# A change to a kernel

A Trainium2 kernel in Tile. Each change is traced through the code before it is run; then its result is given, and at the end why.

## The inputs

From the reference program:

~~~python
D_MODEL = 2048
BATCH = 1
SEQ = 256
DEPTH = 1
GRID_W = 64
CTX_LEN = 256
EPS = 1e-6
ATT_HEADS = 16
ATT_KV_HEADS = 4
ATT_GROUP = ATT_HEADS // ATT_KV_HEADS
ATT_HEAD_DIM = 128
ATT_WIDTH = ATT_HEADS * ATT_HEAD_DIM
ATT_KV_WIDTH = ATT_KV_HEADS * ATT_HEAD_DIM
WINDOW = 128
Q_BLOCK = 128
ROPE_BASE = 10000.0
HG_HEADS = 16
HG_EXPAND = 128
HG_HEAD_V = 128
HG_FDIM = HG_HEADS * HG_EXPAND
HG_VDIM = HG_HEADS * HG_HEAD_V
CHUNK = 64
LB_REST_INIT = 1.5
N_BRANCH = 2
OFF_ATT_Q = 0
OFF_ATT_K = OFF_ATT_Q + ATT_WIDTH
OFF_ATT_V = OFF_ATT_K + ATT_KV_WIDTH
OFF_ATT_G = OFF_ATT_V + ATT_KV_WIDTH
OFF_HG_Q = OFF_ATT_G + ATT_WIDTH
OFF_HG_FF = OFF_HG_Q + HG_FDIM
OFF_HG_FB = OFF_HG_FF + HG_FDIM
OFF_HG_I = OFF_HG_FB + HG_FDIM
OFF_HG_G = OFF_HG_I + HG_VDIM
OFF_MERGE = OFF_HG_G + HG_VDIM
IN_COLS = OFF_MERGE + N_BRANCH * D_MODEL
kernel_name = 'hybrid_hgrn2_swa_sink_block'
_drawn_inputs = setup_inputs
def setup_inputs(seed: int = 0) -> dict:
    key = jax.random.key(seed)
    ks = jax.random.split(key, 17)
    f32 = jnp.float32
    nrm = lambda k, shape: jax.random.normal(k, shape, dtype=f32)
    return {
        'x': nrm(ks[0], (BATCH, SEQ, D_MODEL)),
        'c': nrm(ks[1], (BATCH, D_MODEL)),
        'ctx': nrm(ks[2], (BATCH, CTX_LEN, D_MODEL)),
        'c_ctx': nrm(ks[3], (D_MODEL,)),
        'w_ada': nrm(ks[4], (DEPTH, D_MODEL, 3 * D_MODEL)) * (0.5 * D_MODEL ** -0.5),
        'b_ada': nrm(ks[5], (DEPTH, 3 * D_MODEL)) * 0.02,
        'norm_gain': 1.0 + 0.02 * nrm(ks[6], (DEPTH, D_MODEL)),
        'w_in': nrm(ks[7], (DEPTH, D_MODEL, IN_COLS)) * D_MODEL ** -0.5,
        'b_merge': nrm(ks[8], (DEPTH, N_BRANCH, D_MODEL)) * 0.02,
        'lb_logits_fwd': (0.1 * nrm(ks[9], (DEPTH + 1, HG_FDIM))).at[-1].add(LB_REST_INIT),
        'lb_logits_bwd': (0.1 * nrm(ks[10], (DEPTH + 1, HG_FDIM))).at[-1].add(LB_REST_INIT),
        'hgrn_norm_gain': 1.0 + 0.02 * nrm(ks[11], (DEPTH, HG_VDIM)),
        'w_o_hgrn': nrm(ks[12], (DEPTH, HG_VDIM, D_MODEL)) * HG_VDIM ** -0.5,
        'sink_logits': nrm(ks[13], (DEPTH, ATT_HEADS)) * 0.5,
        'w_o_attn': nrm(ks[14], (DEPTH, ATT_WIDTH, D_MODEL)) * ATT_WIDTH ** -0.5,
        'w_out': nrm(ks[15], (DEPTH, D_MODEL, D_MODEL)) * D_MODEL ** -0.5,
        'final_norm_gain': 1.0 + 0.02 * nrm(ks[16], (D_MODEL,)),
    }
def setup_inputs(seed=0):
    import zlib
    import numpy as np
    out = dict(_drawn_inputs(seed))
    spreads = {}
    factors = {'ctx': 6.502,
     'c_ctx': 3.121,
     'b_ada': 5.965,
     'norm_gain': 8.0,
     'b_merge': 21.596,
     'lb_logits_fwd': 2.936,
     'lb_logits_bwd': 2.984,
     'hgrn_norm_gain': 39.943,
     'sink_logits': 8.0,
     'final_norm_gain': 8.418}
    for name, (base, spread) in spreads.items():
        noise = np.random.default_rng([zlib.crc32(name.encode()), seed]).standard_normal(out[name].shape)
        drawn = base * np.exp(spread * noise) if base else spread * noise
        out[name] = jnp.asarray(drawn.astype(out[name].dtype))
    for name, factor in factors.items():
        out[name] = (out[name] * factor).astype(out[name].dtype)
    return out
~~~

## The kernel

This version passes the check below. Parts that the changes do not touch are left out, as marked.

~~~python
from contextlib import ExitStack
import concourse.bass as bass
import concourse.tile as tile
from concourse import mybir
from concourse._compat import with_exitstack
F32 = mybir.dt.float32
F32R = mybir.dt.float32r
U8 = mybir.dt.uint8
AF = mybir.ActivationFunctionType
ALU = mybir.AluOpType
PSUM = bass.MemoryType.PSUM
P = 128
D = 2048
T = 256
KT = D // P
HD = 128
EPS = 1e-6
NEG = -3.0e38
PRIO = 100000
C_Q, C_K, C_V, C_G = 0, 2048, 2560, 3072
C_HQ, C_FF, C_FB, C_HI, C_HG = 5120, 7168, 9216, 11264, 13312
C_MA, C_MB = 15360, 17408
K_ID = 0
K_COS = 128
K_SIN = K_COS + 2 * HD
K_TRI = K_SIN + 2 * HD
K_END = K_TRI + 2 * P
LEVELS = (1, 2, 4, 8, 16)
@with_exitstack
def block_kernel(ctx: ExitStack, tc: tile.TileContext, x, c, cx, c_ctx, w_ada, b_ada, norm_gain, w_in,
# ... lines 31 to 33 left out
    def pl(name, bufs=1, **kw):
        return tc.tile_pool(name=name, bufs=bufs, **kw)
    few = ctx.enter_context(pl("few", side="right"))
    fp = ctx.enter_context(pl("fp", side="right"))
    pad = ctx.enter_context(pl("pad"))
    base = ctx.enter_context(pl("base"))
    wp = ctx.enter_context(pl("wp"))
    pj = ctx.enter_context(pl("pj", 4, space=PSUM))
    ps = ctx.enter_context(pl("ps", 1, space=PSUM))
    dram = ctx.enter_context(pl("dram", space=bass.MemoryType.DRAM))
    def row_bcast(src, n):
        return bass.AP(src.tensor, src.offset, [[0, P], [1, n]])
    def wload(w, row0, nk, col0, ncol, rp=None):
        raw = (rp or wp).tile([P, 1024], F32, tag="raw", name="raw", bufs=8 if rp else 4)
        rv = raw[:, : len(col0) * nk * ncol].rearrange("p (g k c) -> p g k c", g=len(col0), k=nk)
        for g, co in enumerate(col0):
            nc.sync.dma_start(rv[:, g], w[row0: row0 + nk * P, co: co + ncol].rearrange("(k p) c -> p k c", p=P))
        return raw, rv
    def wchunk(w, row0, nk, col0, ncol):
        cl = col0 if isinstance(col0, tuple) else (col0,)
        raw, rv = wload(w, row0, nk, cl, ncol)
        h = wp.tile([P, 1024], F32R, tag="wh", name="wh", bufs=3)
        lo = wp.tile([P, 1024], F32R, tag="wl", name="wl", bufs=3)
# ... lines 57 to 67 left out
    def bank(name="pj"):
        return pj.tile([P, 512], F32, tag="pj", name=name)
    def proj_tok_g(w, col0, src, toks):
        banks = [bank() for _ in toks]
        for k0 in range(0, KT, 2):
            h, lo = wchunk(w, k0 * P, 2, col0, 512)
            for i, t in enumerate(toks):
                for j in range(2):
                    mm3(banks[i], src(k0 + j, t), (h[:, j, :], lo[:, j, :]), k0 + j == 0, k0 + j == KT - 1)
            yield len(toks) * 6 * 512
        return banks
    def result(g):
        while True:
            try:
                next(g)
            except StopIteration as e:
                return e.value
    def proj_tok(*a):
        return result(proj_tok_g(*a))
    def proj_col_chunk(banks, ch, k0, ntok, nk=4, j0=0):
        h, lo = ch
        for i in range(2):
            cs = slice(i * P, (i + 1) * P)
# ... lines 91 to 94 left out
    def proj_col_g(w, col0):
        banks = [bank() for _ in range(2)]
        for k0 in range(0, KT, 4):
            proj_col_chunk(banks, wchunk(w, k0 * P, 4, col0, 256), k0, 512)
            yield 24 * 512
        return banks
    def proj_col_x_g(w, col0):
        banks = [bank() for _ in range(2)]
        for k0 in range(0, KT, 4):
            h, lo = wchunk(w, k0 * P, 4, col0, 256)
            for i in range(2):
                cs_ = slice(i * P, (i + 1) * P)
                for j in range(4):
                    kt = k0 + j
                    def both():
                        pe.matmul(banks[i].rearrange("p (a t) -> p a t", a=2), h[:, j, cs_], xHL[:, :, kt, :T],
                                  start=kt == 0, stop=kt == KT - 1)
                    if kt == 0:
                        both()
                    pe.matmul(banks[i][:, :T], lo[:, j, cs_], xH[:, kt, :T], start=False, stop=False)
                    if kt:
                        both()
            yield 24 * T
        return banks
# ... lines 119 to 123 left out
    cs = few.tile([P, K_END], F32, name="cs")
# ... lines 125 to 129 left out
    xHL = base.tile([P, 2, KT, 512], F32R, tag="xHL", name="xHL")
    xH, xL = xHL[:, 0], xHL[:, 1]
    cols = pad.tile([P, P], F32, name="cols")
    lbc = pad.tile([P, 4, 16], F32, name="lbc")
# ... lines 134 to 137 left out
    def rstd_of(ss, n, rs):
        w = ss.shape[1]
        pool.tensor_scalar(rs, ss, 1.0 / n, EPS, op0=ALU.mult, op1=ALU.add)
        pool.tensor_tensor(rs, rs, mhalf[:, :w], op=ALU.pow)
    def x_st(kt, t):
        sl = slice(t * P, (t + 1) * P)
        return xH[:, kt, sl], xL[:, kt, sl]
    def gate_chunk(acc, g, k0):
        wr = wload(w_ada, k0 * P, 2, (4096 + 512 * g,), 512)[1][:, 0]
        for j in range(2):
            cc = cg[:, k0 + j: k0 + j + 1]
            if k0 + j == 0:
                dve.tensor_scalar(acc, wr[:, j, :], cc, None, op0=ALU.mult)
            else:
                dve.scalar_tensor_tensor(acc, wr[:, j, :], cc, acc, op0=ALU.mult, op1=ALU.add)
    def gate_end(acc, g):
        tq = ps.tile([P, 512], F32, tag="o" if g == 2 else "tp", name="tqg")
        for q in range(4):
            pe.transpose(tq[:, q * P: (q + 1) * P], acc[:, q * P: (q + 1) * P], ident)
        red = pad.tile([P, 4], F32, tag="redg", name="redg")
        dve.tensor_reduce(red, tq.rearrange("p (q k) -> p q k", q=4), mybir.AxisListType.X, ALU.add)
        gv = gcol[:, 4 * g: 4 * g + 4]
        dve.tensor_tensor(gv, red, gv, op=ALU.add)
    def forget(banks, d, h0, F):
        for i in range(2):
            sg = base.tile([P, 512], F32, tag="sm", name="sg", bufs=3)
            act.activation(sg, banks[i], AF.Sigmoid)
            dve.tensor_scalar(F[:, i, :], sg, lbc[:, 2 + d, h0 + i: h0 + i + 1],
                              lbc[:, d, h0 + i: h0 + i + 1], op0=ALU.mult, op1=ALU.add)
# ... lines 167 to 172 stand in the diff
        mod = st.tile([P, 2, KT, 2], F32, name="mod")
        rows = st.tile([48, P], F32, name="rows")
        rows2 = st.tile([80, P], F32, name="rows2")
        crow = st.tile([48, P], F32, name="crow")
        csig = st.tile([32, P], F32, name="csig")
        ssx = st.tile([P, 4], F32, name="ssx")
        ssy = st.tile([P, 4, 4], F32, name="ssy")
        rsx = st.tile([P, 4], F32, name="rsx")
        st.tile([P, 416], F32, name="space")
        X = st.tile([P, 4, D], F32, name="X")
        rv = lambda a: a.rearrange("(r p) -> r p", p=P)
        with tc.high_priority(3 * PRIO):
            for i in range(4):
                nc.sync.dma_start(X[:, i, :], (x if i < 2 else cx)[(i % 2) * P: (i % 2 + 1) * P, :])
            nc.scalar.dma_start(cs[:, :P], cst[:, :P])
            nc.gpsimd.dma_start(crow[0:16, :], c.rearrange("o (r p) -> (o r) p", p=P))
            nc.gpsimd.dma_start(crow[16:32, :], rv(c_ctx))
            nc.gpsimd.dma_start(crow[32:48, :], rv(b_ada[4096:6144]))
            act.activation(csig, crow[:32], AF.Sigmoid)
            dve.tensor_tensor(crow[:32], csig, crow[:32], op=ALU.mult)
            tp = ps.tile([P, 512], F32, tag="tp", name="tp")
            pe.transpose(tp[:, :48], crow, ident[:48, :48])
            dve.tensor_copy(gcol, tp[:, 32:48])
            dve.tensor_copy(cg, tp[:, 0:16])
            pool.memset(cT, 0.0)
            dve.tensor_copy(cT[:, :, 0:2], tp[:, :32].rearrange("p (i k) -> p k i", i=2))
        nc.gpsimd.dma_start(rows[0:32, :], b_ada[0:4096].rearrange("(r p) -> r p", p=P))
        nc.gpsimd.dma_start(rows[32:48, :], rv(norm_gain))
        tp = ps.tile([P, 512], F32, tag="tp", name="tp")
        pe.transpose(tp[:, :48], rows, ident[:48, :48])
        dve.tensor_copy(cols[:, :48], tp[:, :48])
        dve.tensor_scalar(cols[:, 16:32], cols[:, 16:32], 1.0, None, op0=ALU.add)
        dgx = base.tile([P, 512], F32, tag="bb", name="dgx", bufs=2)
        ones = base.tile([P, 512], F32, tag="bb", name="onesx", bufs=2)[:, :P]
        pool.memset(ones, 1.0)
        rsb = fp.tile([P, 2, 512], F32, tag="acc", name="rsb")[:, 0, :]
        def turn_x(i):
            for n in range(4):
                junk = base.tile([P, 512], F32, tag="sm", name="junk", bufs=3)
# ... lines 212 to 231 left out
            pr_ = ps.tile([P, 512], F32, tag="al2", name="prs")
# ... lines 233 to 235 left out
        def modulation(k, n):
            w = n * P
            pa = ps.tile([P, 512], F32, tag="al1", name="pa")
            for k0 in range(0, KT, 4):
                rv_ = st.tile([P, 2, 4, 256], F32, tag="raw", name="raw", bufs=4)[:, :, :, :w]
                for s_ in range(2):
                    src = w_ada[k0 * P: (k0 + 4) * P, s_ * D + k * P: s_ * D + k * P + w]
# ... lines 243 to 247 left out
            part = base.tile([P, 512], F32, tag="bb", name="part", bufs=2)
# ... lines 249 to 254 left out
            tq = ps.tile([P, 512], F32, tag="tp", name="tq")
# ... lines 256 to 269 left out
        def modulate(kt, between=None, behind=None):
            xm = base.tile([P, 512], F32, tag="sm", name="xm", bufs=3)
            with tc.high_priority(2 * PRIO):
                for i, m in enumerate(halves(xm)):
                    xv_ = X[:, 2 * i: 2 * i + 2, kt * P: (kt + 1) * P]
                    ts = slice(i * T, (i + 1) * T)
                    sh = mod[:, 0, kt, i: i + 1]
# ... lines 277 to 280 left out
                for i in range(2):
                    ts = slice(i * T, (i + 1) * T)
                    sh = mod[:, 0, kt, i: i + 1]
# ... lines 284 to 288 left out
            tb = ps.tile([P, 512], F32, tag="tp", name="tp")
# ... lines 290 to 304 left out
        def first_highs(u, n):
            tg, nb = FIRST[u % 3]
            f = [wp.tile([P, 1024], F32R, tag=tg_, name=tg_, bufs=3)[:, : n * 512] for tg_ in ("wh", "wl")]
# ... lines 308 to 316 left out
        def first_pieces(first, u, k, n):
            for kt in range(k, k + n):
                last = kt == KT - 1
                parts = [[], [], []]
                for b in range(3):
                    h, lo = chunks[u][b]
# ... lines 323 to 348 left out
            idle = ps.tile([P, 512], F32, tag="tp", name="idle")
# ... lines 350 to 352 left out
        with tc.manual_schedule(engines={mybir.EngineType.PE, mybir.EngineType.SP}):
# ... lines 354 to 359 left out
        with tc.manual_schedule(engines={mybir.EngineType.PE, mybir.EngineType.SP, mybir.EngineType.Activation,
                                         mybir.EngineType.DVE}):
# ... lines 362 to 371 left out
            rest(16)
            first = [(bank(), bank()), (bank(), bank()),
                     tuple(ps.tile([P, 512], F32, tag=tg, name="pf") for tg in ("o", "al2"))]
            plan = {0: 2, 2: 3, 3: 9}
            for u, (k, n) in enumerate(UNITS):
                lows = first_highs(u, n)
                modulate(k, *lows)
                for kt in range(k + 1, k + n):
                    modulate(kt)
                after = iter(())
                if u + 1 < len(UNITS):
                    after = modulation(*UNITS[u + 1])
                if u == 3:
                    bounds()
                for i, _ in enumerate(first_pieces(first, u, k, n)):
                    take(after, plan.get(i, 0))
# ... lines 388 to 403 stand in the diff
        if late is not None:
            pool.tensor_copy(bb[:, 0:1], late)
        nc.gpsimd.dma_start(bb, row_bcast(b_merge[row: row + 1, n * 512: (n + 1) * 512], 512))
        return bb
    hp = ctx.enter_context(pl("hg", reuse_waits="tile"))
    bH = hp.tile([P, KT, T], F32R, name="bH")
    bL = hp.tile([P, KT, T], F32R, name="bL")
    zero = few.tile([P, 1], F32, name="zero")
    pool.memset(zero, 0.0)
    zeros = zero.to_broadcast([P, T])
    def pair(g, p, grp, F, banks_q):
        h0 = 4 * g + 2 * p
        v, vc, _ = grp
        A = hp.tile([P, 4, 512], F32, tag="A", name="A")
        X2 = hp.tile([P, 2048], F32, tag="X2", name="X2")
        E = X2[:, :1024].rearrange("p (d h t) -> p d h t", d=2, h=2)
        qk = hp.tile([P, 2, 512], F32, tag="qk", name="qk")
        qT, ksum = qk[:, 0, :], qk[:, 1, :]
        Kmt = hp.tile([P, 2, 512], F32, tag="Km", name="Kmt")
        def v3(ap):
            return ap.rearrange("p (h t) -> p h t", h=2)
        for i in range(2):
            pool.memset(E[:, 0, i, T - 1: T], 1.0)
            pool.memset(E[:, 1, i, 0:1], 1.0)
            fa = F[0][:, i, T + 1: 512]
            ea = E[:, 0, i, 0: T - 1]
            rev = lambda a: bass.AP(a.tensor, a.offset + T - 2, [list(a.ap[0]), [-1, T - 1]])
            dve.tensor_tensor_scan(rev(ea), rev(fa), zeros[:, : T - 1], 1.0, ALU.mult, ALU.add)
            dve.tensor_tensor_scan(E[:, 1, i, 1:T], F[1][:, i, T: 511], zeros[:, : T - 1], 1.0, ALU.mult, ALU.add)
        for d in range(2):
            dve.scalar_tensor_tensor(E[:, d], F[d][:, :, T:512], -1.0, E[:, d], op0=ALU.add, op1=ALU.mult)
        for d in range(2):
            act.activation(v3(A[:, 3 * d, :]), F[d][:, :, 0:T], AF.Identity, scale=-1.0, bias=1.0)
        for i in range(2):
            qs = halves_sum(banks_q[i], "sm", 3)
            qi = qT[:, i * T: (i + 1) * T]
            act.activation(qi, qs, AF.Sigmoid)
            dve.tensor_tensor(qi, qi, qs, op=ALU.mult)
# ... lines 442 to 452 left out
        def copies(b):
            for slots, a in ((kslot, 0), (qslot, 1)):
                if b in slots:
                    dst, src = slots[b], mix(a, 3 - 2 * a, 0, 512, b)
# ... lines 457 to 464 left out
        def level(al, c0, b):
            n = 64 if b == 64 else 32
            for a in range(4):
                for g in range(4):
# ... lines 469 to 471 left out
                    if b == 0:
                        ky, mv = ksum[:, s0: s0 + 32], qT[:, t0: t0 + 32]
                    elif b in qslot:
                        ky, mv = cut(kslot[b], s0, 32), cut(qslot[b], t0, n)
                    else:
                        ky = cut(kslot[b], s0, 32)
                        o = o.rearrange("p (n two b) -> p n two b", two=2, b=b)
                        mv = mix(1, 1, t0, n, b)
                    pe.matmul(o, ky, mv, start=True, stop=True, tile_position=(0, 32 * g))
        def keep(al, c0, b):
# ... lines 482 to 487 left out
            src = al[:, c0: c0 + P].rearrange("p (a b) -> p a b", a=4)
# ... lines 489 to 493 left out
        def spread():
            for g in range(4):
                rows = slice(32 * g, 32 * g + 32)
# ... lines 497 to 525 left out
        def al_bank():
            return ps.tile([P, 512], F32, tag=alt(), name="al")
# ... lines 528 to 543 left out
        S = so[:, 0, :].rearrange("p (d h v) -> p d h v", d=2, h=2)
# ... lines 545 to 575 left out
        KT = Kmt[:, 0, :]
# ... lines 577 to 610 left out
        rstd_of(ss, HD, rs)
        for t in range(2):
            for i in range(2):
                dve.scalar_tensor_tensor(ot[:, t, i, :], ob[:, t, i, :], rs[:, 2 * t + i: 2 * t + i + 1],
                                         grp[2][:, t, (2 * p + i) * HD: (2 * p + i + 1) * HD],
                                         op0=ALU.mult, op1=ALU.mult)
        def turned():
            to = ps.tile([P, 2, 2, HD], F32, tag="tp", name="to")
# ... lines 619 to 621 left out
            for i in range(2):
                h = h0 + i
                gc = cols[:, 112 + h: 113 + h]
                tv = to[:, i].rearrange("p t v -> p (t v)")
                act.activation(bH[:, h, :], tv, AF.Copy, scale=gc)
                dve.scalar_tensor_tensor(bL[:, h, :], tv, gc, bH[:, h, :].bitcast(F32), op0=ALU.mult, op1=ALU.subtract)
        done[:] = [turned]
    done = []
    def run(g):
        for _ in g:
            pass
    STEP = 24 * 512
    def weave(g, filler):
        ahead = 0
        for want in g:
            ahead -= want * STEP
            while ahead < 0:
                got = next(filler, None)
                if got is None:
                    break
                ahead += got
        run(filler)
    def alternate(g, filler, n):
        for _ in g:
# ... lines 646 to 667 stand in the diff
                gate_chunk(accT[:, 0, :], g, k0)
                yield
            gate_end(accT[:, 0, :], g)
        yield
        tg = ps.tile([P, 512], F32, tag="tp", name="tgr")
        pe.transpose(tg[:KT, :P], gcol, ident)
        grow_ = base.tile([P, 512], F32, tag="sm", name="grow", bufs=3)
        act.activation(grow_[:KT, :P], tg[:KT, :P], AF.Copy)
# ... lines 676 to 696 stand in the diff
            if count[0] >= 3 * STEP:
# ... lines 698 to 708 stand in the diff
        if bb is None:
            bb = bias_row(row, n)
        for t in range(2):
            dve.tensor_tensor(dst[:, t, :], bm[t], bb, op=ALU.add)
            act.activation(dst[:, t, :], dst[:, t, :], AF.Sigmoid)
    with tc.manual_schedule(engines={mybir.EngineType.PE}):
# ... lines 715 to 730 stand in the diff
        for _ in range(33):
            next(gate)
    def b_st(kt, t):
        sl = slice(t * P, (t + 1) * P)
        return bH[:, kt, sl], bL[:, kt, sl]
    def part_a(n):
# ... lines 737 to 757 stand in the diff
    def gt_tile(j, shape, name):
        po, tg = G_TAGS[j % 2]
        return po.tile(shape, F32, tag=tg, name=name)
    at = hp
    with tc.manual_schedule(engines={mybir.EngineType.PE}):
# ... lines 763 to 790 stand in the diff
                for t in range(2):
                    for j in range(4):
                        pe.transpose(tks[t][:, j * P: (j + 1) * P], kr[:, 2 * z + t, j, :], ident)
                for t in range(2):
                    dst = [X[:, z: 8: 2, t * P: (t + 1) * P] for X in (XH, XL)]
                    split(dst[0], dst[1], tks[t].rearrange("p (j t) -> p j t", j=4))
                yield
        def group_in(j, st):
            bq = yield from proj_tok_g(w_in, C_Q + 512 * j, x_st, range(2))
            def turn_q(t):
                qr = base.tile([P, 4, HD], F32, tag="bb", name="qr", bufs=2)
                rope(qr, bq[t], t)
                yield
                tk = ps.tile([P, 512], F32, tag="o", name="tkq")
                for i in range(4):
                    pe.transpose(tk[:, i * P: (i + 1) * P], qr[:, i, :], ident)
                qh, ql = [X[:, t].rearrange("p h t -> p (h t)") for X in st["q"]]
                with tc.high_priority(2 * PRIO):
                    act.activation(qh, tk, AF.Copy, scale=HD ** -0.5)
                    dve.scalar_tensor_tensor(ql, tk, HD ** -0.5, qh.bitcast(F32), op0=ALU.mult, op1=ALU.subtract)
            turning = [turn_q(t) for t in range(2)]
            next(turning[0])
            st["q"] = [at.tile([P, 2, 4, P], F32R, tag=tg, name="qTa") for tg in Q_TAGS[j % 2]]
            st["g"] = gt_tile(j, [P, 4, T], "ga")
            for hf in range(2):
                bg = proj_col_x_g(w_in, C_G + 512 * j + 256 * hf)
                for k0 in range(0, KT, 4):
                    next(bg)
                    yield
                    if (hf, k0) == (0, 0):
                        next(turning[1])
                    if hf == 0 and k0 in (4, 12):
                        next(turning[k0 // 8], None)
                for i, b in enumerate(result(bg)):
                    gs = halves_sum(b, "bb", 2)
                    gi = st["g"][:, 2 * hf + i, :]
                    act.activation(gi, gs, AF.Sigmoid)
                    dve.tensor_tensor(gi, gi, gs, op=ALU.mult)
        def attend(sts):
# ... lines 830 to 841 left out
                pr = base.tile([P, 512], F32, tag="sm", name="pr", bufs=3)
# ... lines 843 to 853 left out
                tk = ps.tile([P, 4, P], F32, tag="tp", name="tkp")
# ... lines 855 to 863 left out
                br = base.tile([P, 4, P], F32, tag="bb", name="br", bufs=2)
# ... lines 865 to 868 left out
            for n in range(35):
# ... lines 870 to 878 left out
                yield
        def gates_b(n):
            sgb[n] = yield from proj_tok_g(w_in, C_MB + n * 512, x_st, range(2))
        def fill(sts):
            for j in range(1, 4):
                yield from group_in(j, sts[j])
            yield from gates_b(0)
            sg0 = gt_tile(0, [P, 2, 512], "sgb")
            merge_gate(sgb[0], 0, 1, sg0)
            sgb[0] = sg0
            yield from gates_b(1)
        sts = [{} for _ in range(4)]
        alternate(keys(), group_in(0, sts[0]), 4)
        alternate(attend(sts), fill(sts), 1)
    xv = [at.tile([P, D], F32, tag=tg, name="xv") for tg in ("A", "X2")]
    fg = [at.tile([P, 1024], F32, tag=tg, name="fg") for tg in Q_TAGS[0]]
    gt = [at.tile([P, 1024], F32, tag=tg, name="gt") for tg in Q_TAGS[1]]
# ... lines 896 to 898 left out
        nc.gpsimd.dma_start(gt[t], row_bcast(gate_rows[8 * t: 8 * t + 8, :], 1024))
    def part_b(n):
        by = proj_tok(w_oa, n * 512, b_st, range(2))
        for t in range(2):
            yt = base.tile([P, 512], F32, tag="sm", name="yt", bufs=3)
            dve.tensor_tensor(yt, by[t], sgb[n][:, t, :], op=ALU.mult)
            dve.tensor_tensor(y[n][:, t, :], y[n][:, t, :], yt, op=ALU.add)
        tks = [ps.tile([P, 4, P], F32, tag=tg, name="tky") for tg in ("tp", "o")]
        with tc.manual_schedule(engines={mybir.EngineType.PE}):
            for t in range(2):
                for i in range(4):
                    pe.transpose(tks[t][:, i, :], y[n][:, t, i * P: (i + 1) * P], ident)
        for t in range(2):
            ks = slice(4 * n, 4 * n + 4)
            split(XH[:, ks, t * P: (t + 1) * P], XL[:, ks, t * P: (t + 1) * P], tks[t])
    for n in range(4):
# ... lines 915 to 924 stand in the diff
    fin = few.tile([P, 16], F32, name="fin")
    ssf = fin[:, :10].rearrange("p (t n) -> p t n", t=2)
    rsf = fin[:, 10:12]
    def settle(t, bo, c0, width, slot):
        cl = slice(c0, c0 + width)
        ch = slice(c0 % 1024, c0 % 1024 + width)
        ht = base.tile([P, 512], F32, tag="bb", name="ht", bufs=2)[:, :width]
        dve.tensor_tensor(ht, bo, gt[c0 // 1024][:, ch], op=ALU.mult)
        dve.tensor_tensor(xv[t][:, cl], xv[t][:, cl], ht, op=ALU.add)
        sq = base.tile([P, 512], F32, tag="sm", name="fsq", bufs=3)[:, :width]
        act.activation(sq, xv[t][:, cl], AF.Square, accum_out=ssf[:, t, slot: slot + 1])
        dve.tensor_tensor(xv[t][:, cl], xv[t][:, cl], fg[c0 // 1024][:, ch], op=ALU.mult)
    lw = [fp.tile([P, 4, 256], F32, tag=tg, name="lw", bufs=nb) for tg, nb in FIRST] + \
        [hp.tile([P, 4, 256], F32, tag="vc", name="lw")]
    for i in range(4):
        src = w_out[4 * i * P: 4 * (i + 1) * P, D - 256:].rearrange("(k p) c -> p k c", p=P)
        nc.gpsimd.dma_start(lw[i], src)
    def last_weights(i):
        ks = slice(4 * i, 4 * i + 4)
        dve.tensor_tensor(lw[i], lw[i], gt[1][:, 768:].unsqueeze(1).to_broadcast([P, 4, 256]), op=ALU.mult)
        split(bH[:, ks, :], bL[:, ks, :], lw[i])
    for n in range(3):
        bo = [bank() for _ in range(2)]
        for k0 in range(0, KT, 2):
            h, lo = wchunk(w_out, k0 * P, 2, n * 512, 512)
            for t in range(2):
                for j in range(2):
                    mm3(bo[t], y_st(k0 + j, t), (h[:, j, :], lo[:, j, :]), k0 + j == 0, k0 + j == KT - 1)
# ... lines 953 to 957 left out
    bo = [bank() for _ in range(2)]
    for k0 in range(0, KT, 4):
        h, lo = wchunk(w_out, k0 * P, 4, D - 512, 256)
# ... lines 961 to 970 left out
        with tc.manual_schedule(engines={mybir.EngineType.PE}):
# ... lines 972 to 977 left out
            sq = base.tile([P, 512], F32, tag="sm", name="fsq", bufs=3)[:, :256]
# ... lines 979 to 992 left out
def _constants():
# ... lines 994 to 997 left out
    row, col = (tok // 64).astype(np.float32), (tok % 64).astype(np.float32)
# ... lines 999 to 1002 left out
    cos, sin = np.cos(ang), np.sin(ang) * sign
# ... lines 1004 to 1037 left out
~~~

## The check

Each version is built for the chip and then run in the instruction-level simulator with its race detector on. The run must end, and the outputs must be finite and agree with the reference within bounds. A version can fail by a data race, a semaphore race, a deadlock, NaN or inf, wrong values, a read of memory that it has not written, or a refusal by the build. The simulator fills memory that was never written with NaN and refuses most reads of bytes that still belong to an earlier tile. Tile gives a tile its slot at its first write; tiles of one tag take their slots in the order in which the code first writes them, while other ready work may be reordered; a deadlock over slots is found when the kernel is built.

## Change 1, to the kernel above

~~~diff
--- before.py
+++ after.py
@@ -167,6 +167,12 @@
     cg = pad.tile([P, KT], F32, name="cg")
     gcol = few.tile([P, KT], F32, name="gcol")
     gate_rows = dram.tile([KT, P], F32, name="gate_rows")
+    F_dr = [[dram.tile([P, 1024], F32, name=f"F{d}_{n}") for n in range(8)] for d in range(2)]
+    v_dr = [[dram.tile([P, 1024], F32, name=f"v{g}_{t}") for t in range(2)] for g in range(4)]
+    hg_dr = [dram.tile([P, 1024], F32, name=f"hg{g}") for g in range(4)]
+    ma_dr = [dram.tile([P, 1024], F32, name=f"ma{n}") for n in range(4)]
+    mb_dr = [dram.tile([P, 1024], F32, name=f"mb{n}") for n in range(4)]
+    k_dr = dram.tile([P, 2048], F32, name="k_dr")
     FIRST = (("F0", 2), ("F1", 1), ("F0", 2))
     with pl("st", reuse_waits="tile") as st:
         cT = st.tile([P, KT, 32], F32, name="cT")
@@ -388,16 +394,193 @@
                     if i == 3 and u + 1 < len(UNITS):
                         first_loads(u + 1, *UNITS[u + 1])
         with tc.manual_schedule(engines={mybir.EngineType.PE, mybir.EngineType.SP}):
-            first_f = [fp.tile([P, 2, 512], F32, tag=tg, name="ff", bufs=nb) for tg, nb in FIRST]
-            with tc.high_priority(2 * PRIO):
-                for b, (d, h0) in enumerate(((0, 0), (1, 0), (0, 2))):
-                    forget(first[b], d, h0, first_f[b])
-            hi = proj_tok_g(w_in, C_HI, x_st, range(4))
-            bv0 = result(hi)
+            for b, (d, h0) in enumerate(((0, 0), (1, 0), (0, 2))):
+                tg, nb = FIRST[b]
+                ff = fp.tile([P, 2, 512], F32, tag=tg, name="ff", bufs=nb)
+                with tc.high_priority(2 * PRIO):
+                    forget(first[b], d, h0, ff)
+                nc.gpsimd.dma_start(F_dr[d][h0 // 2], ff.rearrange("p i t -> p (i t)"))
             nc.sync.dma_start(cs[:, P:], cst[:, P:])
         mkf = wp.tile([P, 1024], F32, tag="raw", name="mkf", bufs=4)[:, : 32 * len(LEVELS)]
         nc.sync.dma_start(mkf, msk)
         dve.tensor_copy(mk.rearrange("p a b -> p (a b)"), mkf)
+    turn8 = [0]
+    def bank8():
+        i = turn8[0] % 8
+        turn8[0] += 1
+        return bank() if i < 4 else ps.tile([P, 512], F32, tag=("tp", "o", "al1", "al2")[i - 4], name="pm")
+    def half(a, h):
+        return a.rearrange("p (a h t) -> p a h t", a=2, h=2)[:, :, h, :]
+    def pairs_of(a):
+        return a.rearrange("p (a t) -> p a t", a=2)
+    with pl("sp", reuse_waits="tile") as sp:
+        S = sp.tile([P, 2, 4, 8, T], F32R, name="S")
+        def tmp():
+            return sp.tile([P, 1024], F32, tag="T", name="T", bufs=2)
+        def token_sums(g):
+            def a(h, kh):
+                return [X[:, 8 * kh + 4 * g: 8 * kh + 4 * g + 4, :].rearrange("p k (a h t) -> p k a h t", a=2, h=2)
+                        [:, :, :, h, :].bitcast(F32) for X in (xH, xL)]
+            def v(t):
+                return t.rearrange("p (k a t) -> p k a t", k=4, a=2)
+            def put(i, t):
+                ks = slice(4 * g, 4 * g + 4)
+                dst = [S[:, z, i, ks, :].rearrange("p k t -> p (k t)") for z in range(2)]
+                act.activation(dst[0], t, AF.Copy)
+                dve.tensor_tensor(dst[1], t, dst[0].bitcast(F32), op=ALU.subtract)
+            def step(out, x_, y_, op):
+                dve.tensor_tensor(out, x_, y_, op=op)
+            a11, a12, a21, a22 = a(0, 0), a(0, 1), a(1, 0), a(1, 1)
+            p, q = tmp(), tmp()
+            step(v(p), a21[0], a22[0], ALU.add)
+            step(v(q), a21[1], a22[1], ALU.add)
+            step(p, p, q, ALU.add)
+            put(0, p)
+            step(v(q), v(p), a11[0], ALU.subtract)
+            step(v(q), v(q), a11[1], ALU.subtract)
+            put(1, q)
+            for i, b in ((3, a12), (2, a22)):
+                step(v(p), b[0], v(q), ALU.subtract)
+                step(v(p), v(p), b[1], ALU.add)
+                put(i, p)
+        def sums(i):
+            return lambda k: [S[:, z, i, k, :] for z in range(2)]
+        def sides(h, kh):
+            return lambda k: [half(X[:, 8 * kh + k, :], h) for X in (xH, xL)]
+        ORDER = ((0, "b11", sides(0, 0)), (1, "t1", sums(0)), (2, "t2", sums(1)), (3, "b22", sums(3)),
+                 (4, "t3", sums(2)), (5, "b21", sides(0, 1)), (6, "t4", sides(1, 1)))
+        def combos(b):
+            def sub(o, x_, y_):
+                with tc.high_priority(PRIO):
+                    dve.tensor_tensor(o, x_, y_, op=ALU.subtract)
+            t = tmp()
+            yield b["11"]
+            sub(t, b["12"], b["11"])
+            yield t
+            sub(t, b["22"], t)
+            yield t
+            yield b["22"]
+            sub(b["12"], b["22"], b["12"])
+            yield b["12"]
+            yield b["21"]
+            sub(t, b["21"], t)
+            yield t
+        def two(src):
+            h = wp.tile([P, 1024], F32R, tag="wh", name="wh", bufs=3)
+            lo = wp.tile([P, 1024], F32R, tag="wl", name="wl", bufs=3)
+            with tc.high_priority(PRIO):
+                act.activation(h, src, AF.Copy)
+                dve.tensor_tensor(lo, src, h.bitcast(F32), op=ALU.subtract)
+            return h, lo
+        def quad_col(d, h0):
+            co = (C_FF, C_FB)[d] + h0 * HD
+            b = {n: wload(w_in, 1024 * (n[0] == "2"), 8, (co + HD * (n[1] == "2"),), HD)[0]
+                 for n in ("11", "12", "22", "21")}
+            m_ = [bank8()[:, :T] for _ in range(3)]
+            into = {0: (0, True), 1: (1, True), 2: (0, False), 3: (1, False), 4: (0, False), 5: (2, True), 6: (0, False)}
+            sg = [base.tile([P, 512], F32, tag="sm", name="sg", bufs=3) for _ in range(2)]
+            snap = [None] * 2
+            for (i, _, mv), src in zip(ORDER, combos(b)):
+                h, lo = [a.rearrange("p (k c) -> p k c", k=8) for a in two(src)]
+                z, fresh = into[i]
+                for k in range(8):
+                    mh, ml = mv(k)
+                    o = m_[z] if len(mh.shape) == 2 else pairs_of(m_[z])
+                    pe.matmul(o, h[:, k, :], mh, start=fresh and k == 0, stop=False, skip_group_check=True)
+                    pe.matmul(o, h[:, k, :], ml, start=False, stop=False, skip_group_check=True)
+                for k in range(8):
+                    mh, ml = mv(k)
+                    o = m_[z] if len(mh.shape) == 2 else pairs_of(m_[z])
+                    pe.matmul(o, lo[:, k, :], mh, start=False, stop=k == 7,
+                              skip_group_check=True)
+                with tc.high_priority(2 * PRIO):
+                    if i in (0, 1):
+                        if i == 0:
+                            snap[0] = base.tile([P, 512], F32, tag="bb", name="sn", bufs=2)
+                        act.activation(snap[0][:, i * T: (i + 1) * T], m_[i], AF.Copy)
+                    elif i == 2:
+                        snap[1] = base.tile([P, 512], F32, tag="bb", name="sn", bufs=2)
+                        act.activation(snap[1][:, :T], m_[0], AF.Copy)
+                    elif i == 3:
+                        dve.tensor_tensor(half(sg[1], 0), pairs_of(m_[1]), pairs_of(snap[1][:, :T]), op=ALU.add)
+                    elif i == 4:
+                        dve.tensor_tensor(half(sg[1], 1), pairs_of(m_[0]), pairs_of(snap[0][:, T:]), op=ALU.add)
+                    elif i == 5:
+                        dve.tensor_tensor(half(sg[0], 0), pairs_of(m_[2]), pairs_of(snap[0][:, :T]), op=ALU.add)
+                    else:
+                        act.activation(half(sg[0], 1), pairs_of(m_[0]), AF.Sigmoid)
+                if i == 4:
+                    act.activation(sg[1], sg[1], AF.Sigmoid)
+                elif i == 5:
+                    act.activation(half(sg[0], 0), half(sg[0], 0), AF.Sigmoid)
+            F = fp.tile([P, 2, 512], F32, tag="F0", name="F0", bufs=2)
+            for i in (1, 0):
+                dve.tensor_scalar(F[:, i, :], sg[i], lbc[:, 2 + d, h0 + i: h0 + i + 1],
+                                  lbc[:, d, h0 + i: h0 + i + 1], op0=ALU.mult, op1=ALU.add)
+            nc.gpsimd.dma_start(F_dr[d][h0 // 2], F.rearrange("p i t -> p (i t)"))
+        def quad_tok(col0, dst):
+            m_ = [None] * 7
+            out = [fp.tile([P, 2, 512], F32, tag="F0", name="vo", bufs=2) for _ in range(2)]
+            sn = {}
+            def add(o, x_, y_):
+                dve.tensor_tensor(o, x_, y_, op=ALU.add)
+            def done_with(i):
+                def place(t, c):
+                    return out[t][:, :, c * T: (c + 1) * T]
+                with tc.high_priority(2 * PRIO):
+                    if i < 2:
+                        sn[i] = base.tile([P, 512], F32, tag="sm", name="sn", bufs=3)
+                        act.activation(sn[i], m_[i], AF.Copy)
+                    elif i == 2:
+                        sn[2] = base.tile([P, 512], F32, tag="bb", name="sn", bufs=2)
+                        add(sn[2], m_[2], sn[0])
+                    elif i == 3:
+                        sn[3] = base.tile([P, 512], F32, tag="bb", name="sn", bufs=2)
+                        add(sn[3], sn[2], sn[1])
+                        add(place(0, 1), pairs_of(m_[3]), pairs_of(sn[3]))
+                    elif i == 4:
+                        add(sn[2], m_[4], sn[2])
+                        add(place(1, 1), pairs_of(sn[2]), pairs_of(sn[1]))
+                    elif i == 5:
+                        add(place(0, 0), pairs_of(m_[5]), pairs_of(sn[0]))
+                    else:
+                        add(place(1, 0), pairs_of(m_[6]), pairs_of(sn[2]))
+            for s in range(2):
+                b = {n: wload(w_in, 1024 * (n[0] == "2") + 512 * s, 4, (col0 + T * (n[1] == "2"),), T)[0]
+                     for n in ("11", "12", "22", "21")}
+                for (i, _, st_), src in zip(ORDER, combos(b)):
+                    h, lo = [a.rearrange("p (k c) -> p k c", k=4) for a in two(src)]
+                    if s == 0:
+                        m_[i] = bank8()
+                    for k in range(4):
+                        sh, sl = [a if len(a.shape) == 3 else pairs_of(a) for a in st_(4 * s + k)]
+                        for z in range(2):
+                            o = m_[i][:, z * T: (z + 1) * T]
+                            pe.matmul(o, sh[:, z, :], h[:, k, :], start=s == 0 and k == 0 and z == 0, stop=False,
+                                      skip_group_check=True)
+                            pe.matmul(o, sh[:, z, :], lo[:, k, :], start=False, stop=False, skip_group_check=True)
+                            pe.matmul(o, sl[:, z, :], h[:, k, :], start=False, stop=s == 1 and k == 3 and z == 1,
+                                      skip_group_check=True)
+                    if s == 1:
+                        done_with(i)
+            for t in range(2):
+                nc.gpsimd.dma_start(dst[t], out[t].rearrange("p a c -> p (a c)"))
+        with tc.manual_schedule(engines={mybir.EngineType.PE}):
+            bv0 = proj_tok(w_in, C_HI, x_st, range(4))
+            for t in range(2):
+                vo = fp.tile([P, 2, 512], F32, tag="F0", name="vo", bufs=2)
+                with tc.high_priority(2 * PRIO):
+                    act.activation(vo[:, 0, :], bv0[t], AF.Copy)
+                    dve.tensor_copy(vo[:, 1, :], bv0[2 + t])
+                nc.gpsimd.dma_start(v_dr[0][t], vo.rearrange("p a c -> p (a c)"))
+            for g in range(2):
+                token_sums(g)
+            for n in range(1, 8):
+                for d in range(2):
+                    if (d, n) != (0, 1):
+                        quad_col(d, 2 * n)
+            for g in range(1, 4):
+                quad_tok(C_HI + 512 * g, v_dr[g])
     biases = {}
     def bias_row(row, n, late=None):
         bb = base.tile([P, 512], F32, tag="bb", name="bb", bufs=2)
@@ -646,22 +829,59 @@
             for _ in range(n):
                 next(filler, None)
         run(filler)
-    def token_values(bv, grp):
-        v = hp.tile([P, 2, 512], F32, tag="v", name="v")
-        vc = hp.tile([P, 2, 512], F32, tag="vc", name="vc")
-        for t in range(4):
-            to_, from_ = (v if t < 2 else vc)[:, t % 2, :], bv[t]
-            if t % 2:
-                dve.tensor_copy(to_, from_)
-            else:
-                act.activation(to_, from_, AF.Copy)
-        grp[:2] = [v, vc]
-    def output_gate(bg, grp):
+    def load_values(g, grp):
+        grp[:2] = [hp.tile([P, 2, 512], F32, tag=tg, name=tg) for tg in ("v", "vc")]
+        for t in range(2):
+            dv = v_dr[g][t].rearrange("p (a c) -> p a c", a=2)
+            for z in (1, 0):
+                nc.gpsimd.dma_start(grp[z][:, t, :], dv[:, z, :])
+    def load_gate(g, grp):
         grp[2] = hp.tile([P, 2, 512], F32, tag="gate", name="gate")
+        nc.gpsimd.dma_start(grp[2].rearrange("p t c -> p (t c)"), hg_dr[g])
+    def output_gate(g):
+        bg = yield from proj_tok_g(w_in, C_HG + 512 * g, x_st, range(2))
         for t in range(2):
             sg = base.tile([P, 512], F32, tag="sm", name="sgg", bufs=3)
             act.activation(sg, bg[t], AF.Sigmoid)
-            dve.tensor_tensor(grp[2][:, t, :], bg[t], sg, op=ALU.mult)
+            dve.tensor_tensor(sg, bg[t], sg, op=ALU.mult)
+            nc.gpsimd.dma_start(hg_dr[g][:, t * 512: (t + 1) * 512], sg)
+    def merge_out(row, n):
+        bm = yield from proj_tok_g(w_in, (C_MA, C_MB)[row] + n * 512, x_st, range(2))
+        bb = bias_row(row, n)
+        for t in range(2):
+            sg = base.tile([P, 512], F32, tag="sm", name="sgm", bufs=3)
+            dve.tensor_tensor(sg, bm[t], bb, op=ALU.add)
+            act.activation(sg, sg, AF.Sigmoid)
+            nc.gpsimd.dma_start((ma_dr, mb_dr)[row][n][:, t * 512: (t + 1) * 512], sg)
+    def rope(dst, src, t):
+        cos = cs[:, K_COS + t * HD: K_COS + (t + 1) * HD].unsqueeze(1).to_broadcast([P, 4, HD])
+        dve.tensor_tensor(dst, src.rearrange("p (h d) -> p h d", h=4), cos, op=ALU.mult)
+        tmp = base.tile([P, 4, 2, 2, 32], F32, tag="bb", name="rt", bufs=2)
+        sv = src.rearrange("p (h a s d) -> p h a s d", h=4, a=2, s=2)
+        sn = cs[:, K_SIN + t * HD: K_SIN + (t + 1) * HD].rearrange("p (a s d) -> p a s d", a=2, s=2)
+        for s in range(2):
+            dve.tensor_tensor(tmp[:, :, :, s, :], sv[:, :, :, 1 - s, :],
+                              sn[:, :, s, :].unsqueeze(1).to_broadcast([P, 4, 2, 32]), op=ALU.mult)
+        tf = tmp.rearrange("p h a s d -> p h (a s d)")
+        dve.tensor_tensor(dst, dst, tf, op=ALU.add)
+    XH, XL = xH[:, :, T:], xL[:, :, T:]
+    def split(dh, dl, src, **kw):
+        act.activation(dh, src, AF.Copy, **kw)
+        dve.tensor_tensor(dl, src, dh.bitcast(F32), op=ALU.subtract)
+    def attn_keys():
+        bk = yield from proj_tok_g(w_in, C_K, x_st, range(4))
+        for t in range(4):
+            kr_ = base.tile([P, 512], F32, tag="sm", name="kr", bufs=3)
+            if t < 2:
+                rope(kr_.rearrange("p (h d) -> p h d", h=4), bk[t], t)
+            else:
+                act.activation(kr_, bk[t], AF.Copy)
+            nc.gpsimd.dma_start(k_dr[:, t * 512: (t + 1) * 512], kr_)
+    def attn_values():
+        bv = yield from proj_tok_g(w_in, C_V, x_st, range(4))
+        for t in range(4):
+            rows = slice(8 + 2 * t, 10 + 2 * t)
+            split(XH[:, rows, :], XL[:, rows, :], bv[t].rearrange("p (r c) -> p r c", r=2))
     def gates():
         for g in range(4):
             for k0 in range(0, KT, 2):
@@ -676,21 +896,35 @@
         nc.gpsimd.dma_start(gate_rows, grow_[:KT, :P])
         while True:
             yield
-    def inputs(n, grp, res):
-        g, p = divmod(n, 2)
-        h0 = 2 * n
-        if n == 1:
-            output_gate((yield from proj_tok_g(w_in, C_HG, x_st, range(2))), grp)
-        F = [first_f[2] if h0 == 2 and d == 0 else
-             fp.tile([P, 2, 512], F32, tag=f"F{d}", name=f"F{d}", bufs=2 - d) for d in range(2)]
-        if h0 > 2:
-            forget((yield from proj_col_g(w_in, C_FF + h0 * HD)), 0, h0, F[0])
-        forget((yield from proj_col_g(w_in, C_FB + h0 * HD)), 1, h0, F[1])
-        if p == 0:
-            bv = yield from proj_tok_g(w_in, C_HI + 512 * g, x_st, range(4))
-            token_values(bv, grp)
-            output_gate((yield from proj_tok_g(w_in, C_HG + 512 * g, x_st, range(2))), grp)
-        res[:] = [F, (yield from proj_col_x_g(w_in, C_HQ + h0 * HD))]
+    def load_forgets(n):
+        F = [fp.tile([P, 2, 512], F32, tag=f"F{d}", name=f"F{d}", bufs=2 - d) for d in range(2)]
+        for d in (1, 0):
+            nc.gpsimd.dma_start(F[d].rearrange("p i t -> p (i t)"), F_dr[d][n])
+        return F
+    def side_work():
+        for step in ((output_gate(1), merge_out(0, 0), output_gate(2)), (attn_keys(),),
+                     (merge_out(0, 1), output_gate(3), merge_out(0, 2)),
+                     (merge_out(0, 3), merge_out(1, 2), merge_out(1, 3)), (attn_values(),)):
+            for g in step:
+                yield from g
+                yield 0
+    side = side_work()
+    SIDE = (13, 14, 9, 13, 14, 13, 14, 9)
+    def inputs(n, res):
+        units, F = 0, None
+        for _ in range(SIDE[n]):
+            got = next(side, None)
+            if got is None:
+                break
+            units += got
+            if F is None and n < 7 and units >= 4 * STEP:
+                F = load_forgets(n + 1)
+            yield got
+        if n < 7:
+            F = F or load_forgets(n + 1)
+            res[:] = [F, (yield from proj_col_x_g(w_in, C_HQ + 2 * (n + 1) * HD))]
+        else:
+            run(side)
     def with_gates(filler):
         for got in filler:
             count[0] += got
@@ -698,11 +932,6 @@
                 count[0] -= 3 * STEP
                 next(gate)
             yield got
-    def merge_inputs():
-        for n in range(3):
-            bm = yield from proj_tok_g(w_in, C_MA + n * 512, x_st, range(2))
-            y[n] = fp.tile([P, 2, 512], F32, tag="F0" if n < 2 else "F1", name="y", bufs=2 if n < 2 else 1)
-            merge_gate(bm, n, 0, y[n])
     y = [None] * 4
     def merge_gate(bm, n, row, dst):
         bb = biases.pop((row, n), None)
@@ -715,16 +944,15 @@
         accT = fp.tile([P, 2, 512], F32, tag="acc", name="acc")
         gate, count = gates(), [0]
         grps = [[None] * 3 for _ in range(4)]
-        token_values(bv0, grps[0])
-        res = [first_f[:2], None]
+        res = [load_forgets(0), None]
+        run(output_gate(0))
         res[1] = result(proj_col_x_g(w_in, C_HQ))
         for n in range(8):
-            if n == 7:
-                for m in range(2):
-                    biases[0, m] = bias_row(0, m, res[0][0][:, 0, 0:1])
+            if n % 2 == 0:
+                load_values(n // 2, grps[n // 2])
+                load_gate(n // 2, grps[n // 2])
             nxt = [None] * 2
-            weave(pair(n // 2, n % 2, grps[n // 2], *res),
-                  with_gates(inputs(n + 1, grps[(n + 1) // 2], nxt) if n < 7 else merge_inputs()))
+            weave(pair(n // 2, n % 2, grps[n // 2], *res), with_gates(inputs(n, nxt)))
             res = nxt
         for f in done:
             f()
@@ -737,21 +965,17 @@
         by = proj_tok(w_oh, n * 512, b_st, range(2))
         for t in range(2):
             dve.tensor_tensor(y[n][:, t, :], by[t], y[n][:, t, :], op=ALU.mult)
-    part_a(0)
-    bm = proj_tok(w_in, C_MA + 3 * 512, x_st, range(2))
-    y[3] = hp.tile([P, 2, 512], F32, tag="vc", name="y")
-    merge_gate(bm, 3, 0, y[3])
-    for n in range(1, 4):
+    for n in range(4):
+        y[n] = hp.tile([P, 2, 512], F32, tag="vc", name="y") if n == 3 else \
+            fp.tile([P, 2, 512], F32, tag="F0" if n < 2 else "F1", name="y", bufs=2 if n < 2 else 1)
+        nc.gpsimd.dma_start(y[n].rearrange("p t c -> p (t c)"), ma_dr[n])
+    for n in range(4):
         part_a(n)
-    XH, XL = xH[:, :, T:], xL[:, :, T:]
     def k_mov(j):
         return XH[:, 2 * j: 2 * j + 2, :], XL[:, 2 * j: 2 * j + 2, :]
     def v_st(kt, j):
         r, co = 8 + 2 * kt + j // 2, (j % 2) * HD
         return XH[:, r, co: co + HD], XL[:, r, co: co + HD]
-    def split(dh, dl, src, **kw):
-        act.activation(dh, src, AF.Copy, **kw)
-        dve.tensor_tensor(dl, src, dh.bitcast(F32), op=ALU.subtract)
     sgb = {}
     Q_TAGS = (("v", "qk"), ("gate", "so"))
     G_TAGS = ((hp, "Km"), (fp, "acc"))
@@ -763,28 +987,8 @@
         sk = few.tile([P, 16], F32, name="sk")
         pool.tensor_copy(sk[:, 0:1], gcol[:, 0:1])
         nc.gpsimd.dma_start(sk, row_bcast(sink, 16))
-        def rope(dst, src, t):
-            cos = cs[:, K_COS + t * HD: K_COS + (t + 1) * HD].unsqueeze(1).to_broadcast([P, 4, HD])
-            dve.tensor_tensor(dst, src.rearrange("p (h d) -> p h d", h=4), cos, op=ALU.mult)
-            tmp = base.tile([P, 4, 2, 2, 32], F32, tag="bb", name="rt", bufs=2)
-            sv = src.rearrange("p (h a s d) -> p h a s d", h=4, a=2, s=2)
-            sn = cs[:, K_SIN + t * HD: K_SIN + (t + 1) * HD].rearrange("p (a s d) -> p a s d", a=2, s=2)
-            for s in range(2):
-                dve.tensor_tensor(tmp[:, :, :, s, :], sv[:, :, :, 1 - s, :],
-                                  sn[:, :, s, :].unsqueeze(1).to_broadcast([P, 4, 2, 32]), op=ALU.mult)
-            tf = tmp.rearrange("p h a s d -> p h (a s d)")
-            dve.tensor_tensor(dst, dst, tf, op=ALU.add)
-        bk = proj_tok(w_in, C_K, x_st, range(4))
         kr = at.tile([P, 4, 4, HD], F32, tag="A", name="kr")
-        for t in range(4):
-            if t < 2:
-                rope(kr[:, t], bk[t], t)
-            else:
-                act.activation(kr[:, t], bk[t].rearrange("p (h d) -> p h d", h=4), AF.Copy)
-        bv = proj_tok(w_in, C_V, x_st, range(4))
-        for t in range(4):
-            rows = slice(8 + 2 * t, 10 + 2 * t)
-            split(XH[:, rows, :], XL[:, rows, :], bv[t].rearrange("p (r c) -> p r c", r=2))
+        nc.gpsimd.dma_start(kr.rearrange("p t h d -> p (t h d)"), k_dr)
         def keys():
             for z in range(2):
                 tks = [ps.tile([P, 512], F32, tag=tg, name="tkk") for tg in ("tp", "o")]
@@ -915,10 +1119,11 @@
         part_b(n)
         if n < 3:
             sgn = gt_tile(n + 1, [P, 2, 512], "sgb")
-            merge_gate(sgb[n + 1], n + 1, 1, sgn)
+            if n == 0:
+                merge_gate(sgb[1], 1, 1, sgn)
+            else:
+                nc.gpsimd.dma_start(sgn.rearrange("p t c -> p (t c)"), mb_dr[n + 1])
             sgb[n + 1] = sgn
-        if n < 2:
-            sgb[n + 2] = proj_tok(w_in, C_MB + (n + 2) * 512, x_st, range(2))
     def y_st(kt, t):
         sl = slice(t * P, (t + 1) * P)
         return XH[:, kt, sl], XL[:, kt, sl]
~~~

### Trace

1. Hunks in order.
   - DRAM tiles `F_dr`, `v_dr`, `hg_dr`, `ma_dr`, `mb_dr` and `k_dr` are added.
   - The first three forget tiles go to DRAM. Pool `sp` is added, with `S` and tag `T`; `quad_col` and `quad_tok` do seven-product matrix multiplies over eight rotating banks (`pj` x4, `tp`, `o`, `al1`, `al2`).
   - `load_values`, `load_gate`, `output_gate`, `merge_out`, `attn_keys` and `attn_values` replace direct uses; `rope`, `split`, `XH` and `XL` move up.
   - `load_forgets`, `side_work`, `SIDE` and a new `inputs` replace the old one; `merge_inputs` goes.
   - The main loop loads values and gates; `y`, `kr` and the later `sgb` tiles are loaded from DRAM.

2. Is the algebra right? `token_sums` puts S1 = A21+A22 in slot 0, S2 = S1-A11 in 1, A12-S2 in 3, and A22-S2 = A11-A21 in 2. `combos` yields B11, T1 = B12-B11, T2 = B22-T1, B22, B22-B12, B21, B21-T2. `ORDER` pairs them with A11, S1, S2, slot 3, slot 2, A12, A22. These are Winograd's products, with the last one negated, so it is added. The pairing closes.

3. `quad_col` sums, with P1..P7 in `ORDER`'s order. `snap[0]` takes P1 and P2, and `snap[1]` takes P1+P3. At i=3, `m_[1]` is P2+P4 and adding `snap[1]` gives C12. At i=4, `m_[0]` is P1+P3+P5 and adding P2 gives C22. At i=5, `m_[2]`+P1 is C11. At i=6, `m_[0]` alone is C21. Column half 2 goes to `sg[1]`, which agrees with the column offset `HD` of the weight loads, and token half 2 to `half(.,1)`.

4. `quad_tok` sums: `sn[2]` is P1+P3, `sn[3]` adds P2, and `place(0,1)` adds P4. Then `sn[2]` gains P5, and `place(1,1)` adds P2. `place(0,0)` is P6+P1 and `place(1,0)` is P7+`sn[2]`. Each instruction has at most one PSUM input. `out[t][:, a, :]` has a=0 for x and 1 for ctx; `load_values` sends `dv[:, 0]` to `v` and `dv[:, 1]` to `vc`, the old `token_values` layout. `bv0` is packed alike.

5. Shapes and indices. A `quad_col` weight is 8*128 = 1024 elements, a `quad_tok` one 4*256 = 1024. For s=1, the row offset 512 matches `st_(4 * s + k)`. `sides` gives [128,2,128] and `sums` gives 256 flat; both branches use `pairs_of` where needed. `S` is written as F32R by ACT and DVE for all four slots and both k groups before any quad's code.

6. Could an accumulate flag wipe a partial sum? In `quad_tok` two halves share a bank, but `start=s == 0 and k == 0 and z == 0` occurs once. The Trainium skill's PSUM page says such a matmul clears bits over the whole bank and a later unflagged matmul overwrites where clear, so z=1 begins correctly on disjoint columns. In `quad_col` each accumulator has its own bank; `fresh` is true for i=0, 1, 5 only, once per bank. On the chip `stop` midway changes nothing: that page states `last_mm` has no observable effect; these matmuls also carry `skip_group_check=True`. Snapshots between groups are ordered by Tile's dependencies.

7. Eight banks: thirteen `quad_col` calls use 39 turns, so the first `quad_tok` starts at index 7 and takes 7,0,1,2,3,4,5; the next takes 6,7,0,1,2,3,4. Index 7 waits for `sn[0]`'s copy, whose matmuls are already earlier in PE order. No wait points forwards.

8. Slots. Each `quad_col` takes four `raw` of 4, and each is released by ACT and DVE work that waits on `wh`/`wl` slots freed by earlier matmuls and, for the subtractions in `combos`, on a `T` slot. `T` has 2: `p` and `q`, then one per call of `combos`. `sm` has 3: two `sg`, or two `sn`. `bb` has 2: two snapshots; `sn[2]` and `sn[3]` likewise. `F0` has 2: two `vo`, stored and freed. All first writes follow code order. No cycle appears.

9. Space for `sp`: `S` is 2*4*8*256*4 = 65536 B and `T` is 2*4096, together 73728 B. It closes before `hp` opens. `hp` holds `bH`+`bL` 32768, `A`+`X2` 16384, and `qk`, `Km`, `v`, `vc`, `gate`, `so` at 4096 each = 24576 (`so` must hold the 4096 B `Q_TAGS` tile): 73728 B from these alone. The kernel already fits `hp` at the same place, so `sp` fits. Other SBUF tags keep their sizes.

10. Is every DRAM tile written before its read? `F_dr`: the first loop writes [0][0], [1][0], [0][1]; the quad loop writes both d for n=1..7 except (0,1). All 16 are covered. `v_dr[0]` comes from `bv0`, 1..3 from `quad_tok`. `ma_dr` 0..3 and `mb_dr` 2, 3 come from `side_work`; `mb_dr` 0, 1 are never read, because `gates_b(0)` and `gates_b(1)` still compute them. The new DRAM tiles carry unique names.

11. `side_work` timing: eleven generators of 8 yields plus one zero, 99; `SIDE` sums to 99. `hg_dr[0]` precedes the loop. Gate 1 ends at item 9, within n=0, and is read at n=2. Gate 2 ends at 27 (n=1), read at n=4. Gate 3 ends at 54, inside n=4 (50 to 63), read at n=6. `attn_keys` fills n=2 and `attn_values` n=7.

12. Could suspended side work exhaust `pj`? After n=0, 13 items leave `merge_out(0, 0)` holding two banks while `proj_col_x_g` takes two: four of four. Pair 1 starts by reading its q banks with `halves_sum`, freeing two; the merge then finishes before `output_gate(2)`. n=3 and n=5 stop likewise halfway. The four-bank key and value projections begin only at 27 and 90, with no side bank held. That closes.

13. Does `attn_values` destroy ctx tokens early? `split` writes `XH[:, 8:16, :]`, columns 256..511, after its own eight chunks are issued. Forgets and input values ended in `sp`, keys ended at n=2, and the other projections read `:T` or `range(2)`. Tile orders the write after the reads.

14. Gates: fillers total nine 2-token projections of 4 steps (36), two of 8 (16), and seven q projections of 2 (14): 66 STEP, so 22 `next(gate)`; with 33 after the loop that is 55, beyond the 34 needed. `gate_end` for g=0 and 1 lands mid-loop on `tp`. Whether `pair` keeps a `tp` tile across a yield lies in left-out lines; the printed user, `turned`, has no printed yield. `gate_end(2)` on `o` falls after the loop.

15. Late tiles: `y` uses `F0`, `F0`, `F1`, `vc` after the last pair. `kr` is [128,2048], matching `k_dr`. `sgn` n=1 reuses `Km` after `part_b(0)`, n=2 reuses `acc` after `part_b(1)`. `F1` for n+1 waits only on pair n's opening scans.

16. Weighing: no fault was found. The riskiest new access is the shared-bank accumulation in `quad_tok`, closed by the single `start=s == 0 and k == 0 and z == 0`. What remains open is the shifted `tp` use in step 14. The forecast is a pass.

Verdict before the run: it passes the check (chance of passing: 77 in 100).

### Result

The version passed the check. It also gave the right result on a Trainium2 chip.

## Why change 1 passed

A near version deadlocked:

~~~text
DeadlockException: Deadlock detected!
Tile vc_8650 (needed by I-8651, InstDMACopy from kernel.py::835) is waiting for a slot of tag 'vc' (without tag= or offset=, a tile's tag is its name) of pool 'hg' (bufs=1); all of that tag's slots are held by vc_7342.
Tile X2_7997 (needed by I-8000, InstMemset from kernel.py::607) is waiting for a slot of tag 'X2' (without tag= or offset=, a tile's tag is its name) of pool 'hg' (bufs=1); all of that tag's slots are held by X2_7350.
Tile v_8649 (needed by I-8652, InstDMACopy from kernel.py::835) is waiting for a slot of tag 'v' (without tag= or offset=, a tile's tag is its name) of pool 'hg' (bufs=1); all of that tag's slots are held by v_7341.
[cut]
~~~

From that version to this one (the hunks that bear on the fault; 2 others are left out):

~~~diff
--- before.py
+++ after.py
@@ -906,6 +908,7 @@
             for g in step:
                 yield from g
+                yield 0
     side = side_work()
-    SIDE = (12, 12, 8, 12, 12, 12, 12, 8)
+    SIDE = (13, 14, 9, 13, 14, 13, 14, 9)
     def inputs(n, res):
         units, F = 0, None
~~~

The build could most easily have broken when `attn_keys()` takes all four `pj` banks during n=2. After it, `inputs` asks for two more through `proj_col_x_g`. The generator reads its banks only after its last yield. With `yield 0` the ninth item runs that tail, and `SIDE` gives n=2 nine items, so the key banks' readers are written before the q matmuls.

The near version gave n=2 eight items and no zero yield, so the readers fell into n=3's filler. There `pair` first writes an `sm` tile from `banks_q`; `kr_` is a later `sm` tile.

- The q matmuls wait for a key bank.
- That bank waits for `kr_`'s instructions.
- `kr_` waits behind the `sm` tile that reads q.

PE order is manual, so the rest of the pair stops too. The message fits: `X2_7997` waits on `X2_7350`, `v_8649` on `v_7341`. These are likely pairs 3 and 2 and value groups 2 and 1; the printed part of the message, which is cut, names neither `pj` nor `sm`.

The rule is the slot order given under the check: one tag's tiles are first written in code order.

The trace in hindsight. The forecast was right. Step 12 decided it, with step 11's recounted 99 items. But step 12 closed the key projection by where it begins ("with no side bank held"), not by its tail at item 36, which frees the four banks before the q projection; the zero yield was counted without its purpose.

Step 15 is false in "waits only on pair n's opening scans": `F[1]` is also read by `scalar_tensor_tensor(E[:, d]` and by the `act.activation` into `A`.

Step 14's doubt over `tp` rested on left-out lines; the build and simulator pass settle it for this version. The other counts recompute.

To carry over. When a generator reads its PSUM banks after its last yield and a caller counts items, check that the count includes the resumption that runs the tail before the next code asks for banks of the same tag, if the banks still held and the new ones together exceed the tag's slots.
